# The decode-sample tile of the key/value projection in the attention block: plain fp32 matmuls spread over four PSUM quadrants

A Trainium2 kernel in raw Bass, reviewed for correctness before it was run.

## The reference

~~~python
import math
import jax, jax.numpy as jnp
from jax import lax
import numpy as np
D_MODEL = 1024
BATCH = 1
SEQ = 1024
DEPTH = 1
DEC_BATCH = 8
DEC_SEQ = 1
PAST_LEN = 1024
PAGE_SIZE = 128
GROUPS = ((128, 1), (512, 4), (2048, 16))
N_GROUPS = 3
HD_A = 64
H_G = D_MODEL // 256
A_QKV = N_GROUPS * 3 * H_G * HD_A
A_OUT = H_G * HD_A
Q_BLOCK = 128
ATTN_SCALE = HD_A ** -0.5
N_BUCKETS = 32
REL_MAX_DIST = 2048
HB = D_MODEL // 128
DK = 128
DV = 128
B_QK = HB * DK
B_V = HB * DV
CONV_W = 4
CONV_DIM = 2 * B_QK + B_V
CHUNK = 64
N_IN = A_QKV + CONV_DIM + B_V + 2 * HB + 2 * D_MODEL
SPLIT_IDX = [A_QKV, A_QKV + CONV_DIM, A_QKV + CONV_DIM + B_V, A_QKV + CONV_DIM + B_V + HB,
             A_QKV + CONV_DIM + B_V + 2 * HB, A_QKV + CONV_DIM + B_V + 2 * HB + D_MODEL]
D_FF = -(-8 * D_MODEL // (3 * 256)) * 256
EPS = 1e-6
kernel_name = "hybrid_dilated_attn_gated_deltanet_decode_step"
def _rms_norm(x, w):
    x32 = x.astype(jnp.float32)
    y = x32 * lax.rsqrt(jnp.mean(x32 * x32, axis=-1, keepdims=True) + EPS)
    return (y * w.astype(jnp.float32)).astype(x.dtype)
def _l2norm(t):
    t = t.astype(jnp.float32)
    return t * lax.rsqrt(jnp.sum(t * t, axis=-1, keepdims=True) + EPS)
def _t5_bucket(dist):
    max_exact = N_BUCKETS // 2
    d = np.maximum(dist, 1).astype(np.float32)
    large = max_exact + (np.log(d / max_exact) / np.log(REL_MAX_DIST / max_exact)
                         * (N_BUCKETS - max_exact)).astype(np.int32)
    large = np.minimum(large, N_BUCKETS - 1)
    return np.where(dist < max_exact, dist, large).astype(np.int32)
def _dilated_attention(q_list, kv_list, rel_bias):
    B, L = q_list[0].shape[:2]
    qb = min(Q_BLOCK, L)
    n_blk = -(-L // qb)
    pad = n_blk * qb - L
    q_pad = [jnp.pad(q, ((0, 0), (0, pad), (0, 0), (0, 0))) for q in q_list]
    biases = []
    for g, (win, dil) in enumerate(GROUPS):
        bucket = _t5_bucket(np.arange(win // dil + 1) * dil)
        biases.append(rel_bias[bucket][:, g * H_G:(g + 1) * H_G].T.astype(jnp.float32))
    def block(b):
        start = b * qb
        i = start + jnp.arange(qb)
        outs, lses = [], []
        for g, (win, dil) in enumerate(GROUPS):
            kv = kv_list[g]
            l_tot = kv.shape[1]
            lb = l_tot - L
            n_keys = win // dil + 1
            idx = lb + i[:, None] - dil * jnp.arange(n_keys)[None, :]
            valid = idx >= 0
            kv_sel = jnp.take(kv, jnp.clip(idx, 0, l_tot - 1), axis=1)
            qg = lax.dynamic_slice_in_dim(q_pad[g], start, qb, axis=1)
            s = (jnp.einsum('bqhd,bqjhd->bhqj', qg, kv_sel[:, :, :, 0]).astype(jnp.float32) * ATTN_SCALE
                 + biases[g][None, :, None, :])
            s = jnp.where(valid[None, None], s, -jnp.inf)
            m = jnp.max(s, axis=-1, keepdims=True)
            p = jnp.exp(s - m)
            den = jnp.sum(p, axis=-1, keepdims=True)
            o = jnp.einsum('bhqj,bqjhd->bqhd', (p / den).astype(kv.dtype), kv_sel[:, :, :, 1])
            outs.append(o.astype(jnp.float32))
            lses.append(jnp.transpose((m + jnp.log(den))[..., 0], (0, 2, 1)))
        wts = jax.nn.softmax(jnp.stack(lses), axis=0)
        o = jnp.einsum('gbqh,gbqhd->bqhd', wts, jnp.stack(outs))
        return o.astype(q_list[0].dtype)
    o = lax.map(block, jnp.arange(n_blk))
    o = jnp.moveaxis(o, 0, 1).reshape(B, n_blk * qb, H_G, HD_A)
    return o[:, :L]
def _causal_conv(x, buf, w):
    L = x.shape[1]
    xc = jnp.concatenate([buf.astype(x.dtype), x], axis=1)
    y = xc[:, 0:L] * w[0]
    for j in range(1, CONV_W):
        y = y + xc[:, j:j + L] * w[j]
    return jax.nn.silu(y), xc[:, -(CONV_W - 1):]
def _gated_delta_rule(q, k, v, g, beta, S0):
    f32 = jnp.float32
    B, L = q.shape[:2]
    C = min(CHUNK, L)
    n = -(-L // C)
    pad = n * C - L
    def prep(t):
        t = t.astype(f32)
        t = jnp.pad(t, [(0, 0), (0, pad)] + [(0, 0)] * (t.ndim - 2))
        t = t.reshape((B, n, C) + t.shape[2:])
        return jnp.moveaxis(t, 3, 1)
    q, k, v, g, beta = prep(q), prep(k), prep(v), prep(g), prep(beta)
    q = q * (DK ** -0.5)
    kb = k * beta[..., None]
    vb = v * beta[..., None]
    gc = jnp.cumsum(g, axis=-1)
    tril = jnp.tril(jnp.ones((C, C), dtype=bool))
    strict = jnp.tril(jnp.ones((C, C), dtype=bool), -1)
    decay = jnp.exp(jnp.where(tril, gc[..., :, None] - gc[..., None, :], -jnp.inf))
    A = jnp.where(strict, jnp.einsum('bhncd,bhnmd->bhncm', kb, k) * decay, 0.0)
    eye = jnp.eye(C, dtype=f32)
    T = lax.linalg.triangular_solve(A + eye, jnp.broadcast_to(eye, A.shape), left_side=True,
                                    lower=True, unit_diagonal=True)
    u = T @ vb
    w = T @ (kb * jnp.exp(gc)[..., None])
    attn = jnp.einsum('bhncd,bhnmd->bhncm', q, k) * decay
    def step(S, xs):
        q_c, k_c, u_c, w_c, attn_c, gc_c = xs
        v_new = u_c - w_c @ S
        o_c = (q_c * jnp.exp(gc_c)[..., None]) @ S + attn_c @ v_new
        g_last = gc_c[..., -1]
        S = (S * jnp.exp(g_last)[..., None, None]
             + jnp.einsum('bhck,bhcv->bhkv', k_c * jnp.exp(g_last[..., None] - gc_c)[..., None], v_new))
        return S, o_c
    xs = tuple(jnp.moveaxis(t, 2, 0) for t in (q, k, u, w, attn, gc))
    S, o = lax.scan(step, S0.astype(f32), xs)
    o = jnp.moveaxis(o, 0, 2).reshape(B, -1, n * C, DV)[:, :, :L]
    return jnp.transpose(o, (0, 2, 1, 3)), S
def _gated_rmsnorm(o, z, w):
    o32 = o.astype(jnp.float32)
    o32 = o32 * lax.rsqrt(jnp.mean(o32 * o32, axis=-1, keepdims=True) + EPS) * w.astype(jnp.float32)
    return o32 * jax.nn.silu(z.astype(jnp.float32))
def _layer(x, kv_bufs, S0, conv_buf, p, l):
    Bsz, L, _ = x.shape
    h = _rms_norm(x, p['norm_pre_mix'][l])
    proj = h @ p['w_in'][l]
    a_qkv, b_qkv, z, b_pre, a_pre, gate_a, gate_b = jnp.split(proj, SPLIT_IDX, axis=-1)
    a_qkv = a_qkv.reshape(Bsz, L, N_GROUPS, 3, H_G, HD_A)
    q_list = [a_qkv[:, :, g, 0] for g in range(N_GROUPS)]
    kv_new = [a_qkv[:, :, g, 1:] for g in range(N_GROUPS)]
    kv_all = [jnp.concatenate([kv_bufs[g].astype(x.dtype), kv_new[g]], axis=1) for g in range(N_GROUPS)]
    o_a = _dilated_attention(q_list, kv_all, p['rel_bias']).reshape(Bsz, L, A_OUT)
    conv_out, conv_new = _causal_conv(b_qkv, conv_buf, p['conv_w'][l])
    qd, kd, vd = jnp.split(conv_out, [B_QK, 2 * B_QK], axis=-1)
    qd = _l2norm(qd.reshape(Bsz, L, HB, DK))
    kd = _l2norm(kd.reshape(Bsz, L, HB, DK))
    vd = vd.reshape(Bsz, L, HB, DV)
    beta = jax.nn.sigmoid(b_pre.astype(jnp.float32))
    g = -jnp.exp(p['a_log'][l].astype(jnp.float32)) * jax.nn.softplus(
        a_pre.astype(jnp.float32) + p['dt_bias'][l].astype(jnp.float32))
    o_b, S = _gated_delta_rule(qd, kd, vd, g, beta, S0)
    o_b = _gated_rmsnorm(o_b, z.reshape(Bsz, L, HB, DV), p['norm_delta'][l]).reshape(Bsz, L, B_V).astype(x.dtype)
    mix = (jax.nn.sigmoid(gate_a) * (o_a @ p['w_branch_a'][l])
           + jax.nn.sigmoid(gate_b) * (o_b @ p['w_branch_b'][l]))
    x = x + _rms_norm(mix @ p['w_out'][l], p['norm_post_mix'][l])
    h = _rms_norm(x, p['norm_pre_ffn'][l])
    gt, up = jnp.split(h @ p['w_ffn_in'][l], 2, axis=-1)
    x = x + _rms_norm((jax.nn.silu(gt) * up) @ p['w_ffn_out'][l], p['norm_post_ffn'][l])
    return x, kv_new, S.astype(x.dtype), conv_new
def _trunk(x, kv_caches, S_cache, conv_cache, p, is_prompt):
    Bsz = x.shape[0]
    kv_out = [[] for _ in range(N_GROUPS)]
    S_out, conv_out = [], []
    for l in range(DEPTH):
        if is_prompt:
            bufs = [jnp.zeros((Bsz, 0, 2, H_G, HD_A), x.dtype) for _ in range(N_GROUPS)]
            S0 = jnp.zeros((Bsz, HB, DK, DV), jnp.float32)
            cb = jnp.zeros((Bsz, CONV_W - 1, CONV_DIM), x.dtype)
        else:
            bufs = [kv_caches[g][l] for g in range(N_GROUPS)]
            S0 = S_cache[l]
            cb = conv_cache[l]
        x, kv_new, S, cb_new = _layer(x, bufs, S0, cb, p, l)
        for g, (win, _) in enumerate(GROUPS):
            rows = kv_new[g]
            kv_out[g].append(rows[:, -min(win, rows.shape[1]):] if is_prompt else rows)
        S_out.append(S)
        conv_out.append(cb_new)
    return (x, jnp.stack(kv_out[0]), jnp.stack(kv_out[1]), jnp.stack(kv_out[2]),
            jnp.stack(S_out), jnp.stack(conv_out))
def setup_inputs(seed: int = 0) -> dict:
    key = jax.random.key(seed)
    ks = jax.random.split(key, 22)
    f32 = jnp.float32
    nrm = lambda k, shape: jax.random.normal(k, shape, f32)
    lens = [min(w, PAST_LEN) for (w, _) in GROUPS]
    dt = jnp.exp(jax.random.uniform(ks[12], (DEPTH, HB), f32, math.log(1e-3), math.log(1e-1)))
    return {
        'x_prompt': nrm(ks[0], (BATCH, SEQ, D_MODEL)),
        'x_sample': nrm(ks[1], (DEC_BATCH, DEC_SEQ, D_MODEL)),
        'cache_kv_w128': nrm(ks[2], (DEPTH, DEC_BATCH, lens[0], 2, H_G, HD_A)),
        'cache_kv_w512': nrm(ks[3], (DEPTH, DEC_BATCH, lens[1], 2, H_G, HD_A)),
        'cache_kv_w2048': nrm(ks[4], (DEPTH, DEC_BATCH, lens[2], 2, H_G, HD_A)),
        'state_delta': 0.1 * nrm(ks[5], (DEPTH, DEC_BATCH, HB, DK, DV)),
        'state_conv': nrm(ks[6], (DEPTH, DEC_BATCH, CONV_W - 1, CONV_DIM)),
        'rel_bias': 0.5 * nrm(ks[7], (N_BUCKETS, N_GROUPS * H_G)),
        'norm_pre_mix': 1.0 + 0.02 * nrm(ks[8], (DEPTH, D_MODEL)),
        'w_in': nrm(ks[9], (DEPTH, D_MODEL, N_IN)) * D_MODEL ** -0.5,
        'conv_w': nrm(ks[10], (DEPTH, CONV_W, CONV_DIM)) * CONV_W ** -0.5,
        'a_log': jnp.log(jax.random.uniform(ks[11], (DEPTH, HB), f32, 1.0, 16.0)),
        'dt_bias': dt + jnp.log(-jnp.expm1(-dt)),
        'norm_delta': 1.0 + 0.02 * nrm(ks[13], (DEPTH, DV)),
        'w_branch_a': nrm(ks[14], (DEPTH, A_OUT, D_MODEL)) * A_OUT ** -0.5,
        'w_branch_b': nrm(ks[15], (DEPTH, B_V, D_MODEL)) * B_V ** -0.5,
        'w_out': nrm(ks[16], (DEPTH, D_MODEL, D_MODEL)) * D_MODEL ** -0.5,
        'norm_post_mix': 1.0 + 0.02 * nrm(ks[17], (DEPTH, D_MODEL)),
        'norm_pre_ffn': 1.0 + 0.02 * nrm(ks[18], (DEPTH, D_MODEL)),
        'w_ffn_in': nrm(ks[19], (DEPTH, D_MODEL, 2 * D_FF)) * D_MODEL ** -0.5,
        'w_ffn_out': nrm(ks[20], (DEPTH, D_FF, D_MODEL)) * D_FF ** -0.5,
        'norm_post_ffn': 1.0 + 0.02 * nrm(ks[21], (DEPTH, D_MODEL)),
    }
def reference(x_prompt, x_sample, cache_kv_w128, cache_kv_w512, cache_kv_w2048, state_delta, state_conv,
              rel_bias, norm_pre_mix, w_in, conv_w, a_log, dt_bias, norm_delta, w_branch_a, w_branch_b,
              w_out, norm_post_mix, norm_pre_ffn, w_ffn_in, w_ffn_out, norm_post_ffn):
    p = {'rel_bias': rel_bias, 'norm_pre_mix': norm_pre_mix, 'w_in': w_in, 'conv_w': conv_w,
         'a_log': a_log, 'dt_bias': dt_bias, 'norm_delta': norm_delta, 'w_branch_a': w_branch_a,
         'w_branch_b': w_branch_b, 'w_out': w_out, 'norm_post_mix': norm_post_mix,
         'norm_pre_ffn': norm_pre_ffn, 'w_ffn_in': w_ffn_in, 'w_ffn_out': w_ffn_out,
         'norm_post_ffn': norm_post_ffn}
    y_prompt, kv128_p, kv512_p, kv2048_p, delta_p, conv_p = _trunk(
        x_prompt, None, None, None, p, True)
    y_sample, kv128_s, kv512_s, kv2048_s, delta_s, conv_s = _trunk(
        x_sample, (cache_kv_w128, cache_kv_w512, cache_kv_w2048), state_delta, state_conv, p, False)
    return (y_prompt, y_sample, kv128_p, kv512_p, kv2048_p, delta_p, conv_p,
            kv128_s, kv512_s, kv2048_s, delta_s, conv_s)
_drawn_inputs = setup_inputs
def setup_inputs(seed=0):
    import zlib
    import numpy as np
    out = dict(_drawn_inputs(seed))
    spreads = {}
    factors = {'norm_delta': 3.446, 'norm_post_mix': 3.485, 'norm_pre_ffn': 3.508, 'norm_post_ffn': 4.752}
    for name, (base, spread) in spreads.items():
        noise = np.random.default_rng([zlib.crc32(name.encode()), seed]).standard_normal(out[name].shape)
        drawn = base * np.exp(spread * noise) if base else spread * noise
        out[name] = __import__('jax').numpy.asarray(drawn.astype(out[name].dtype))
    for name, factor in factors.items():
        out[name] = (out[name] * factor).astype(out[name].dtype)
    return out
~~~

## The kernel before

This version passed the check below.

Parts that the change does not touch are left out, as marked.

~~~python
import math
from contextlib import ExitStack
import concourse.bass as bass
from concourse import mybir
FP = mybir.dt.float32
FR = mybir.dt.float32r
ACT = mybir.ActivationFunctionType
ALU = mybir.AluOpType
AX = mybir.AxisListType
P = 128
D = 1024
L = 1024
NS = 8
NT = L // P
T = L + NS
KT = D // P
NG, HA, HD = 3, 4, 64
HB, DK = 8, 128
LEVELS = 3
SUB = 16
NB = P // SUB
FF = 2816
FT = FF // P
TP = 1056
CUTS = (slice(0, 352), slice(352, 704), slice(704, T))
WIDE = tuple(c.stop - c.start for c in CUTS)
A_QKV = NG * 3 * HA * HD
# ... lines 28 to 31 left out
EPS = 1e-6
CS = 28
# ... lines 34 to 51 left out
def build(nc, a, o):
    ctx = ExitStack()
    with ctx:
        n_names = [0]
        def sb(stack, name, shape, dt=FP):
            return stack.enter_context(nc.sbuf_tensor(name, shape, dt))
        def right(stack, name, shape, dt=FP):
            return stack.enter_context(nc.sbuf_tensor(name, shape, dt, side="right"))
        def pb(stack, name):
            return stack.enter_context(nc.psum_tensor(name, [P, 512], FP))
        live = []
        def sem(name):
            n_names[0] += 1
            live.append(nc.alloc_semaphore(name=f"{name}_{n_names[0]}"))
            return live[-1]
        def pool_sem(name):
            n_names[0] += 1
            return nc.alloc_semaphore(name=f"{name}_{n_names[0]}")
# ... lines 70 to 74 left out
        def dram(name, shape):
            return nc.dram_tensor(name, shape, FP, kind="Internal").ap()
# ... lines 77 to 81 left out
        diff_scr = dram("diff_scr", (NT // 2, P, FT // 2, P))
        act_s_scr = dram("act_s_scr", (2, P, FT // 2, NS))
        bias_row = dram("bias_row", (NG * HA, 3 * P))
        bias_scr = dram("bias_scr", (NG * HA, P, 3 * P))
        right(ctx, "edge", [P, 24])
        early = ExitStack()
        xT_hi = sb(early, "xT_hi", [P, KT, TP], FR)
        xT_lo = sb(early, "xT_lo", [P, KT, TP], FR)
        ident = sb(early, "ident", [P, P])
        norm_dv = sb(early, "norm_dv", [P, 1])
        conv_new = sb(early, "conv_new", [P, 24, 3 + NS])
        ident_ones = sb(early, "ones", [P, P])
        banks = [pb(ctx, f"bank{i}") for i in range(8)]
        stat = sb(early, "stat", [P, 2, 4])
        def norm_buffers(s):
            rows = [right(s, f"rows{j}", [P, D]) for j in range(2)]
            normed = [right(s, f"normed{j}", [P, D]) for j in range(2)]
            return rows, normed, right(s, "sq", [P, D]), right(s, "wrow", [P, D])
        def norm_steps(row_tile, weight, memory):
            rows, normed, sq, wrow = memory
            loaded = [ev("loaded"), ev("loaded")]
            const, squared = sem("const"), [ev("squared", 3, -1), ev("squared", 3, -1)]
            made = [ev("made", 1, -1), ev("made", 1, -1)]
            turned = [ev("turned", 2, -1), ev("turned", 2, -1)]
            hi_done = [ev("hi", 2), ev("hi", 2)]
            lo_done = [ev("lo", 2, -1), ev("lo", 2, -1)]
            eps, ident_ld = sem("eps"), sem("ident_ld")
            def at(t):
                return t // 2, t % 2, P if t < NT else NS
            def load_weight(sp):
                sp.dma_start(wrow[:], weight.partition_broadcast(P)).then_inc(const, 16)
            def load(sp, t):
                i, j, n = at(t)
                sp.wait_ge(made[j].sem, made[j].at(i, 0))
                sp.dma_start(rows[j][:n], row_tile(t)).then_inc(loaded[j].sem, 16)
            def act_begin(act):
                start(act, 1, *(e.sem for e in squared))
# ... lines 119 to 136 left out
            def split_hi(act, t):
                i, j, n = at(t)
                for half in range(2):
                    act.wait_ge(turned[j].sem, turned[j].at(i, half + 1))
                    src = banks[2 * j + half][:].rearrange("p (k c) -> p k c", k=4)[:, :, :n]
                    nc.scalar.activation(
                        xT_hi[:, 4 * half:4 * half + 4, bass.ds(t * P, n)], src,
                        ACT.Copy).then_inc(hi_done[j].sem, 1)
            def dve_begin(v):
                start(v, 1, *(e.sem for e in made + lo_done))
                nc.vector.memset(stat[:, :, 3:4], EPS).then_inc(eps, 1)
                nc.vector.memset(ident_ones[:], 1.0)
                v.wait_ge(const, 16)
            def center(v, t):
                i, j, n = at(t)
                v.wait_ge(squared[j].sem, squared[j].at(i, 3))
                v.wait_ge(turned[j].sem, turned[j].at(i, 0))
                nc.vector.scalar_tensor_tensor(normed[j][:n], rows[j][:n], stat[:n, j, 2:3],
                                               wrow[:n], ALU.mult, ALU.mult).then_inc(made[j].sem, 1)
            def split(v, t):
                i, j, n = at(t)
                for half in range(2):
                    v.wait_ge(hi_done[j].sem, hi_done[j].at(i, half + 1))
                    src = banks[2 * j + half][:].rearrange("p (k c) -> p k c", k=4)[:, :, :n]
                    cols = (slice(None), slice(4 * half, 4 * half + 4), bass.ds(t * P, n))
                    nc.vector.tensor_tensor(xT_lo[cols], src, xT_hi[cols].bitcast(FP),
                                            ALU.subtract).then_inc(lo_done[j].sem, 1)
            def pe_begin(pe):
                start(pe, 1, *(e.sem for e in turned))
                pe.wait_ge(ident_ld, 16)
            def turn(pe, t):
                i, j, n = at(t)
                pe.wait_ge(made[j].sem, made[j].at(i))
                for half in range(2):
                    pe.wait_ge(lo_done[j].sem, lo_done[j].at(i, half - 1) if half else lo_done[j].at(i, 0))
                    for k in range(4):
                        last = nc.tensor.transpose(banks[2 * j + half][:, k * P:k * P + n],
                                                   normed[j][:n, (4 * half + k) * P:(4 * half + k + 1) * P],
                                                   ident[:n, :n])
                    last.then_inc(turned[j].sem, 1)
            def made_columns(pe, t, half):
                i, j, _ = at(t)
                pe.wait_ge(lo_done[j].sem, lo_done[j].at(i, half + 1))
            return (load_weight, load, act_begin, act_ready, stats, split_hi, dve_begin, center, split, pe_begin, turn,
                    made_columns)
        xs = a["x_sample"].rearrange("b s d -> (b s) d")
        xp = a["x_prompt"][0]
        def beta_buffers(s):
# ... lines 185 to 199 left out
        oa_s = sb(oa_stack, "oa_s", [P, 2, NS]); qT_s = sb(oa_stack, "qT_s", [P, NG, 2, NS])
        def split_weights_hi(act, dst, src):
            return nc.scalar.activation(dst, src, ACT.Copy)
        def split_lo(v, dst, src, hi):
            return nc.vector.tensor_tensor(dst, src, hi.bitcast(FP), ALU.subtract)
        def passes(out, stat_hi, stat_lo, mov_hi, mov_lo, start, stop):
            nc.tensor.matmul(out, stat_lo, mov_hi, start=start, stop=False)
            nc.tensor.matmul(out, stat_hi, mov_lo, start=False, stop=False)
            return nc.tensor.matmul(out, stat_hi, mov_hi, start=False, stop=stop)
        w_in = a["w_in"][0].rearrange("(k p) n -> p k n", p=P)
        def beta_decay_steps(memory, s):
            raw, w, ch, x, t, lnb, tri = memory
            hi, lo = w[:, :, :16], w[:, :, 16:]
            par, ea = sb(s, "ba_par", [P, 2, HB]), sb(s, "ba_ea", [P, HB])
# ... lines 214 to 224 left out
            def pe_first(pe):
                pe.wait_ge(sp_lo, 1)
                for g in range(3):
                    c = CUTS[g]
                    for k in range(KT):
                        nc.tensor.matmul(banks[g][:32, :WIDE[g]], w[:, k], xT_hi[:, k, c], start=k == 0, stop=False)
                        last = nc.tensor.matmul(banks[g][:16, :WIDE[g]], hi[:, k], xT_lo[:, k, c],
                                                start=False, stop=k == KT - 1)
                    last.then_inc(pj, 1)
# ... lines 234 to 325 left out
        HS = HD + 2
        att_stack = ExitStack()
        kv_s = sb(att_stack, "kv_s", [NS, NG, 2 * HA * HD])
        kvs_scr = dram("kvs_scr", (NS, NG, 2, HA * HD))
        MX, DEN = HA * HD + HA, HA * HD
        def key_rows(g, t):
            if g == 0:
                return lambda x: x[:, t * P:(t + 1) * P]
            if g == 1:
                c, n = t // 2, t % 2
                return lambda x: x[:, c + 4 * P * n:c + 4 * P * n + 4 * P - 3:4]
            return lambda x: x[:, t:L - NT + t + 1:NT]
        def dram_rows(g, t, x):
            if g == 0:
# ... lines 340 to 373 left out
        def attention_block(used, begun, hd, hd_keys, hd_rest):
            with ExitStack() as s:
                KV, Q = 2 * HA * HD, HA * HD
                with ExitStack() as weights:
                    kv_hi = right(weights, "a_kv_hi", [P, KT, KV], FR); q_hi = right(weights, "a_q_hi", [P, KT, Q], FR)
                    with ExitStack() as place:
                        kv_raw = right(place, "a_kv_raw", [P, KT, KV]); q_raw = right(place, "a_q_raw", [P, KT, Q])
                    kv_lo = right(weights, "a_kv_lo", [P, KT, KV], FR); q_lo = right(weights, "a_q_lo", [P, KT, Q], FR)
                    with ExitStack() as place:
                        norm_memory = norm_buffers(place)
                    kv1, kT1 = right(weights, "a_kv1", [P, NT, KV]), right(weights, "a_kT1", [P, 2, L])
                    right(weights, "a_rest", [P, 32])
# ... lines 386 to 400 left out
                tile_done = [ev("tile_done", 3, 1) for j in range(2)]
                group = [ev("group", 6, 2) for g in range(2)]
                evac = [ev("evac", 6, 2) for g in range(3)]
                cn, k_ld = ev("cn", 3), [sem("sa_k") for _ in range(2)]
                begun.extend([conv_ld, own_ld, *wld, *k_ld, cn.sem, *(e.sem for e in whi + wlo + tile_done + group + evac)])
                kv0, kT0 = sb(s, "a_kv0", [P, NT, KV]), sb(s, "a_kT0", [P, 2, L])
                older = len(live)
                with ExitStack() as place:
                    (bias_load, bias_store, bias_products, bias_copies, bias_taken, bias_spread,
                     bias_over) = bias_steps(place)
                (beta_load, beta_pe, beta_turn, beta_sums, beta_act1, beta_act, beta_act2, beta_act3, beta_dve1, beta_dve2,
                 beta_dve3, beta_over) = beta_decay_steps(beta_memory, s)
                used.extend(live[older:])
                kv2, kT2 = (kv0, kv1), (kT0, kT1)
                qT = sb(s, "a_qT", [P, 2, T])
                bias = sb(s, "a_bias", [P, HA, 2 * P])
                sc = [sb(s, f"a_sc{j}", [P, HA, 2 * P]) for j in range(2)]
                pT = sb(s, "a_pT", [P, HA * 2 * P])
                os_ = sb(s, "a_os", [P, 2, HA * HS]); nm = sb(s, "a_nm", [P, 2, HA])
                N = dict(kv_hi=1, kv_lo=1, q_hi=1, q_lo=1, kvd=9, kv_ev=9, ktd=8, kt_ev=8, qd=6, q_ev=6, qs=1,
                         sd=8, st=16, mx=8, nm=8, ex=8, ptd=8, pt_ev=8, pv=8, oe=8)
                E = {k: ev("a_" + k, n) for k, n in N.items()}
                kv_ld, q_ld, bld = sem("a_kv_ld"), sem("a_q_ld"), sem("a_bld")
                kv_first, kv_half, kv_half_lo = sem("a_kv_first"), sem("a_kv_half"), sem("a_kv_half_lo")
                kvo = [sem("a_kvo") for _ in range(NG)]
                oso = [sem("a_oso") for _ in range(2)]
                KVO = (3, 6, 10)
                done = sums(NT * [KT + 1])
                SPLIT_Q = 4
                AHEAD = NG - 1
                older = len(live)
                (norm_weight, norm_load, norm_act, norm_ready, norm_stats, norm_hi, norm_dve, norm_center, norm_lo, norm_pe,
                 norm_turn, norm_made) = norm_steps(lambda t: xs if t == NT else xp[t * P:(t + 1) * P],
                                                    a["norm_pre_mix"][0], norm_memory)
                used.extend(live[older:])
                block = s.enter_context(nc.Block())
                def inc(ins, name):
                    ins.then_inc(E[name].sem, 1)
                def wt(eng, name, g, k):
                    if E[name].at(g, k) > 0:
                        eng.wait_ge(E[name].sem, E[name].at(g, k))
                @block.gpsimd
                def _(pool):
                    wt(pool, "pv", 0, 1)
                    wt(pool, "ex", 0, 2)
                    wt(pool, "oe", 0, 1)
                    pool.wait_ge(oso[0], 16)
                    for x in used:
                        pool.sem_clear(x)
                HEAD_COLUMNS = (CONV0, CONV0 + D, CONV0 + 2 * D)
                PER_TILE = 4
                early_bank = (7, 3)
# ... lines 453 to 473 left out
                def head_steps(pe):
                    for n in range(3):
                        m, g, j, u = at_tile(n)
                        for k in range(KT):
# ... lines 478 to 483 left out
                            c = CUTS[g]
                            last = passes(banks[early_bank[n % 2]][:, :WIDE[g]], w_hi[j][:, k], w_lo[j][:, k],
                                          xT_hi[:, k, c], xT_lo[:, k, c], k == 0, k == KT - 1)
                        last.then_inc(group[g].sem if g < 2 else tile_done[j].sem, 1)
                def head_read_out(act, n):
# ... lines 489 to 509 left out
                def _(sp):
                    def load(g, part):
                        c0 = g * 3 * HA * HD
                        if part == "kv":
                            wt(sp, "kvd", g, 0)
                            sp.dma_start(kv_raw[:], w_in[:, :, c0 + Q:c0 + Q + KV]).then_inc(kv_ld, 16)
                        else:
                            wt(sp, "qd", g, 0)
                            sp.dma_start(q_raw[:], w_in[:, :, c0:c0 + Q]).then_inc(q_ld, 16)
                    def first_kv(half, loaded):
                        sp.dma_start(kv_raw[:, half], w_in[:, half, Q:Q + KV]).then_inc(loaded, 16)
                    norm_load(sp, 0)
                    norm_weight(sp)
# ... lines 523 to 535 left out
                    for g in range(NG):
# ... lines 537 to 539 left out
                        out = o[("kv128_p", "kv512_p", "kv2048_p")[g]][0, 0].rearrange("r s h d -> r (s h d)")
                        kv = kv2[g % 2]
                        for t in range(NT + 1):
                            if t == NT:
                                wt(sp, "kv_ev", g, t + 1)
                                dst = o[("kv128_s", "kv512_s", "kv2048_s")[g]][0, :, 0].rearrange("b s h d -> b (s h d)")
                                sp.dma_start(dst, kv_s[:, g]).then_inc(kvo[g], 16)
                                sp.dma_start(kvs_scr[:, g].rearrange("b s c -> b (s c)"), kv_s[:, g]).then_inc(kvo[g], 16)
                            elif g == 2:
                                wt(sp, "kv_ev", g, t + 1)
                                sp.dma_start(dram_rows(2, t, out), kv[:, t]).then_inc(kvo[g], 16)
                            elif (g == 0 and t == NT - 1):
                                wt(sp, "kv_ev", g, t + 1)
                                sp.dma_start(out, kv[:, t]).then_inc(kvo[g], 16)
                            elif g == 1 and t % 2:
                                wt(sp, "kv_ev", g, t + 1)
                                sp.dma_start(out[t // 2::4], kv[:, t]).then_inc(kvo[g], 16)
                        if g + 1 < NG:
# ... lines 558 to 585 left out
                            wt(sp, "ex", g, t + 1)
                            sp.dma_start(dram_rows(g, t, att_scr[g]),
                                         os_[:, t % 2]).then_inc(oso[t % 2], 16)
                    for j in range(2):
                        sp.wait_ge(oso[j], NG * NT // 2 * 16)
                    for g in range(NG):
                        sp.wait_ge(kvo[g], KVO[g] * 16)
                @block.tensor
                def _(pe):
                    def turn_keys(g, t):
                        wt(pe, "kv_ev", g, t + 1)
                        wt(pe, "kt_ev", g, t)
                        for m in range(2):
                            last = nc.tensor.transpose(banks[7][:, m * P:(m + 1) * P],
                                                       kv2[g % 2][:, t, m * P:(m + 1) * P], ident[:])
                        inc(last, "ktd")
                    def kv_steps(g):
                        for t in range(NT + 1):
                            n = P if t < NT else NS
                            sel = key_rows(g, t) if t < NT else (lambda x: x[:, L:T])
                            for k in range(KT):
                                yield t * KT + k + 1
                                if g == 0 and t == 0:
                                    if k == 0:
                                        pe.wait_ge(kv_half_lo, 1)
                                        bias_taken(pe)
                                    if k == 4:
                                        wt(pe, "kv_lo", g, 1)
                                if g == 0 and k % 4 == 0:
                                    norm_made(pe, t, k // 4)
                                if k == 0:
                                    if g:
                                        wt(pe, "kv_lo", g, 1)
                                    wt(pe, "q_ev", g, 0)
                                    wt(pe, "kv_ev", g, max(t - 1, 0))
                                last = passes(banks[5 + t % 2][:n, :], sel(xT_hi[:, k]), sel(xT_lo[:, k]),
                                              kv_hi[:, k], kv_lo[:, k], k == 0, k == KT - 1)
                                if k == 1 and t >= 2:
                                    turn_keys(g, t - 2)
                            inc(last, "kvd")
                        yield (NT + 1) * KT + 2
                        turn_keys(g, NT - 1)
                    def scores(g, t):
                        wt(pe, "st", g, 2 * t - 2 if g == AHEAD and t else 2 * t)
                        ks = blocks(g, t)
                        sel = key_rows(g, t)
                        for h in range(HA):
                            m, r = h // 2, 64 * (h % 2)
                            dst = banks[h % 2][:, m * 256 + 256 - P * len(ks):m * 256 + 256]
                            if g == AHEAD:
                                dst = banks[5 * (t % 2) + h % 2][:, P * m:P * m + P]
                            last = nc.tensor.matmul(dst, sel(qT[r:r + 64, m]),
                                                    kT2[g % 2][r:r + 64, m, ks[0] * P:(t + 1) * P],
                                                    start=True, stop=True)
                        inc(last, "sd")
                    def q_part(g):
                        wt(pe, "q_lo", g, 1)
                        wt(pe, "kv_ev", g, 9); wt(pe, "kt_ev", g, 8)
                        for m in range(2):
                            if g == 0 and m == 1:
                                beta_turn(pe)
                            for c in range(3):
# ... lines 648 to 651 left out
                                for k in range(KT):
                                    last = passes(banks[5 + c][:, :WIDE[c]], q_hi[:, k, m * P:(m + 1) * P],
                                                  q_lo[:, k, m * P:(m + 1) * P], xT_hi[:, k, cs], xT_lo[:, k, cs],
                                                  k == 0, k == KT - 1)
                                inc(last, "qd")
# ... lines 657 to 662 left out
                    def tile(g, t, fill):
# ... lines 664 to 685 left out
                        for h in range(HA):
                            for b, kt_ in enumerate(blocks(g, t)):
                                last = nc.tensor.matmul(banks[4][:, h * P:(h + 1) * P],
                                                        pT[:, (h * nk + b) * P:(h * nk + b + 1) * P],
                                                        kv2[g % 2][:, kt_, 256 + (h // 2) * P:256 + (h // 2 + 1) * P],
                                                        start=(b == 0), stop=(b == nk - 1))
                        inc(last, "pv")
# ... lines 693 to 706 left out
                def _(act):
                    nc.scalar.preload_act_table_set("natural_log_exp_and_others")
                    def split_kv(g):
                        act.wait_ge(kv_ld, (g + 1) * 16)
                        wt(act, "kvd", g, 0)
                        inc(nc.scalar.activation(kv_hi[:], kv_raw[:], ACT.Copy), "kv_hi")
                    def split_q(g):
                        act.wait_ge(q_ld, (g + 1) * 16)
                        wt(act, "qd", g, 0)
                        inc(nc.scalar.activation(q_hi[:], q_raw[:], ACT.Copy), "q_hi")
                    def exps(g, t):
                        wt(act, "nm", g, t + 1)
                        nk = len(blocks(g, t))
                        for h in range(HA):
                            x = sc[t % 2][:, h, (2 - nk) * P:]
                            last = nc.scalar.activation(x, x, ACT.Exp, bias=nm[:, t % 2, h:h + 1],
                                                        accum_out=os_[:, t % 2, DEN + h:DEN + h + 1])
                        inc(last, "ex")
                    def kv_steps(g):
                        for t in range(NT + 1):
                            yield (t + 1) * KT
                            if t == 0 and g >= 2:
                                act.wait_ge(kvo[g - 2], KVO[g - 2] * 16)
                            wt(act, "pv", max(g - 1, 0), 0)
                            wt(act, "kvd", g, t + 1)
                            dst = kv2[g % 2][:, t] if t < NT else kv_s[:, g]
                            inc(nc.scalar.activation(dst, banks[5 + t % 2][:P if t < NT else NS, :], ACT.Copy), "kv_ev")
                    def q_part(g):
                        wt(act, "sd", g, 0)
                        wt(act, "qs", g, 0)
                        for n in range(6):
                            wt(act, "qd", g, n + 1)
                            c = n % 3
                            inc(nc.scalar.activation(qT[:, n // 3, CUTS[c]], banks[5 + c][:, :WIDE[c]],
                                                     ACT.Copy), "q_ev")
                            if n == 2 and g == 0:
                                beta_act2(act)
                            if n == 3 and g + 1 < NG:
                                split_kv(g + 1)
                        wt(act, "q_ev", g, 6)
                        inc(nc.scalar.activation(qT_s[:, g], qT[:, :, L:], ACT.Copy), "qs")
                        if g == 0:
                            beta_act3(act)
                        exps(g, 0)
                    def tile(g, t, fill):
# ... lines 752 to 780 left out
                    act.wait_ge(kv_first, 16)
                    nc.scalar.activation(kv_hi[:, :4], kv_raw[:, :4], ACT.Copy).then_inc(kv_half, 1)
                    norm_stats(act, 1)
                    norm_hi(act, 0)
                    act.wait_ge(kv_ld, 16)
                    inc(nc.scalar.activation(kv_hi[:, 4:], kv_raw[:, 4:], ACT.Copy), "kv_hi")
                    for t in range(1, NT + 1):
                        first.upto((t - 1) * KT)
# ... lines 789 to 800 left out
                def _(v):
                    def out_copy(g, t):
                        wt(v, "pv", g, t + 1)
                        for e in range(2):
                            src = banks[4][:].rearrange("p (m e w) -> p m e w", m=2, e=2)[:, :, e, 64 * e:64 * e + 64]
                            dst = os_[:, t % 2, :DEN].rearrange("p (m e w) -> p m e w", m=2, e=2)[:, :, e]
                            last = nc.vector.tensor_copy(dst, src)
                        inc(last, "oe")
                    def split_kv(g):
                        wt(v, "kv_hi", g, 1)
                        inc(split_lo(v, kv_lo[:], kv_raw[:], kv_hi[:]), "kv_lo")
                    def split_q(g):
                        wt(v, "q_hi", g, 1)
# ... lines 814 to 829 left out
                    def tile(g, t, fill):
# ... lines 831 to 834 left out
                        for e in range(2):
                            src = banks[e][:].rearrange("p (h k) -> p h k", h=2)[:, :, ks]
                            if g == AHEAD:
                                src = banks[5 * (t % 2) + e][:, :256].rearrange("p (m k) -> p m k", m=2)
                            inc(nc.vector.scalar_tensor_tensor(sc[t % 2][:, e::2, ks], src, HD ** -0.5,
                                                               bias[:, e::2, ks], ALU.mult, ALU.add), "st")
                        wt(v, "st", g, 2 * t + 2)
# ... lines 842 to 859 left out
                    v.wait_ge(kv_half, 1)
                    split_lo(v, kv_lo[:, :4], kv_raw[:, :4], kv_hi[:, :4]).then_inc(kv_half_lo, 1)
                    norm_center(v, 1)
                    norm_lo(v, 0)
# ... lines 864 to 1046 left out
        def ffn_block(w_gate, w_up, first_hi, first_lo, raw, sums, after):
# ... lines 1048 to 1050 left out
            FIRST_AT = 3
# ... lines 1052 to 1296 left out
        def last_rows(weight, norm_w, resid, resid_s, out, out_s, w_raw, st_raw, st0):
            KC, SLOTS = FT // 2, 4
            P1, P2, P5, P6, P4, P7, P3 = range(7)
            TILES, ROWS = 28, NT // 2
            PARTS = ((0, 1, 2), (3, 4, 5), (6, 7, 8), (9, 10))
# ... lines 1302 to 1332 left out
            def run(products_over, banks_over, stores_over):
                with ExitStack() as s:
# ... lines 1335 to 1367 left out
                    def halves(f):
                        return (c21[:, f], c22[:, f]) if f < ROWS else (c11[:, f - ROWS], c12[:, f - ROWS])
                    def row_tile(f):
                        return ROWS + f if f < ROWS else f - ROWS
                    def bank_of(p, i):
# ... lines 1373 to 1421 left out
                    def on_sync(sp):
# ... lines 1423 to 1442 left out
                        def residual(f):
                            if f >= 2:
                                sp.wait_ge(made[f % 2], 2 * (f // 2))
                            sp.dma_start(xr[f % 2][:], resid(row_tile(f))).then_inc(x_ld[f % 2], 16)
                        def store(f):
                            for h in range(2):
                                sp.wait_ge(made[f % 2], 2 * (f // 2) + h + 1)
                                sp.dma_start(out(row_tile(f))[:, half[h]], halves(f)[h]).then_inc(stored[f % 2], 16)
                        products_over(sp)
                        for k in range(SLOTS, KC):
# ... lines 1453 to 1760 left out
            return run, first_weights, first_rows, first_hi, first_lo
        def row_start(name, weight, src_scr, w_raw, w0, st_raw, st_hi, st_lo):
            w_ld = [sem("r_wld") for _ in range(4)]; w_hid, w_lod = sem("r_whi"), sem("r_wlo")
            st_ld = [sem("r_stld") for _ in range(2)]
# ... lines 1765 to 1770 left out
            def rows(sp):
                for j in range(2):
                    sp.dma_start(st_raw[j][:, :KT - 1], src[:, :KT - 1, j * P:(j + 1) * P]).then_inc(st_ld[j], 16)
            def w0_hi(act):
                act.wait_ge(w_ld[0], 16)
# ... lines 1776 to 1788 left out
        def row_block(name, src_scr, nk, chunks, weight, norm_w, resid, out, next_norm, w_raw, w0, st_raw, st_hi, st_lo,
# ... lines 1790 to 1794 left out
            with ExitStack() as s, nc.Block() as block:
# ... lines 1796 to 1815 left out
                USES = (NT // 2 + 1, NT // 2)
# ... lines 1817 to 2068 left out
        for x in norm_sems:
            nc.release_semaphore(x)
# ... lines 2071 to 2095 left out
        R = NS * HA
        NKEY = (P, P, 64)
        KEY_ROWS = (slice(0, P), slice(0, P), slice(64, P))
        VECTOR = dict(replicated=1, q_rows=3, q_split=5, own_products=6, self_made=7, merge=9, weighted=17,
                      k_used=16, gathered=22, scaled=23, top=24, maxed=25, inverse=26, probs=27, own_probs=28, diag=29,
                      p_copied=30, own_head=31, taken=32)
        Q_USED = (8, 18, 20)
        TENSOR = dict(q_turned=1, biased=2, spread=3, sc_turned=6, p_turned=7, self_spread=8, pv_done=9, o_turned=10)
        def sample_attention(s, v_c, k_c, vec, ten, exped):
# ... lines 2105 to 2199 left out
            def queries(v):
# ... lines 2201 to 2207 left out
                last.then_inc(vec, 1)
                nc.vector.tensor_copy(sel[:], ident[:NS, :NS]).then_inc(vec, 1)
                turned(v, "q_turned")
                nc.vector.memset(S[:], 0.0)
# ... lines 2212 to 2275 left out
        def merge_steps(s, vec, exped, f):
# ... lines 2277 to 2313 left out
            def rows(pool, t, x):
                def weight(g):
                    return f[:, g, t].unsqueeze(2).to_broadcast([P, HA, HD])
                y = merged[:, t].rearrange("p (h d) -> p h d", h=HA)
# ... lines 2318 to 2324 left out
                nc.gpsimd.tensor_tensor(of[0], of[0], weight(1), ALU.mult)
                nc.gpsimd.tensor_tensor(of[1], of[1], weight(2), ALU.mult).then_inc(row, 1)
                pool.wait_ge(row, 3 * t + 1)
                nc.gpsimd.tensor_tensor(y, y, of[0], ALU.add).then_inc(row, 1)
# ... lines 2329 to 2336 left out
        def heads_block(used):
# ... lines 2338 to 2388 left out
            E = {"cn": cn} | {k: ev(k, n, -1 if k in ("ob", "ssq", "s_oln", "s_add") else 0) for k, n in D1.items()}
# ... lines 2390 to 2396 left out
            GATES, CONVS = "ab", "qkv"
            STEPS = 3 * KT
            per_slot = [10, 2, 3, 3, 44, 4] + LEVELS * [6] + [4, 2] + NT * [4] + [18, 4]
            done = sums(per_slot)
            BASE, DIAG, INVERSE = 4, 5, 6
            APPLY, SCAN = INVERSE + LEVELS, INVERSE + LEVELS + 2
            TAIL = SCAN + NT
# ... lines 2404 to 2420 left out
            FIRST = 3
            PE_SPREAD, PE_SC, PE_P = (80, 88, 99), 112, 130
            V_SPREAD, V_SC, A_SC = (0, 70, 90), 109, 112
            OB_STEP = [66, 74, 82, 90, 98, 106, 114]
# ... lines 2425 to 2463 left out
            def project_act(act, h, prev):
# ... lines 2465 to 2538 left out
                if is_last(h):
                    for x in range(HB - 1):
                        yield OB_STEP[x]
                        act.wait_ge(conv_turned, 1)
                        act.wait_ge(ob_ld[x % 5], 16 * (x // 5 + 1))
                        split_weights_hi(act, xT_hi[:, x, :L], ob_buf[x % 5]).then_inc(ob_hi, 1)
            def project_dve(v, h, prev):
                kind, first, end, more = bounds(h)
# ... lines 2547 to 2602 left out
                if is_last(h):
# ... lines 2604 to 2614 left out
                    for x in range(HB - 1):
                        yield OB_STEP[x]
                        v.wait_ge(ob_hi, x + 1)
                        split_lo(v, xT_lo[:, x, :L], ob_buf[x % 5], xT_hi[:, x, :L]).then_inc(ob_lo, 1)
            def invert_base(eng, ops, i):
                eng.wait_ge(base_out, 16 * i + 16)
# ... lines 2621 to 2776 left out
            def recur_act(act, i, fill):
# ... lines 2778 to 2842 left out
                if i == HB - 1:
                    for b in range(2):
                        cs = slice(512 * b, 512 * b + 512)
                        wt(act, "ob", i, b + 1)
                        split_weights_hi(act, xT_hi[:, HB - 1, cs], ob_out[:, cs]).then_inc(ob_hi, 1)
                    wt(act, "s_ob", i, 1)
                    split_weights_hi(act, xT_hi[:, :, L:T], ob_s[:]).then_inc(ob_hi, 1)
                    return
                wt(act, "ob", i, 2)
                act.dma_start(ob_scr[bass.ds(i, 1)].rearrange("o p t -> (o p) t")[:, :L],
                              ob_out).then_inc(out_dma, 16)
            def recur_dve(v, i, fill):
# ... lines 2855 to 2992 left out
                if i == HB - 1:
                    for b in range(2):
                        cs = slice(512 * b, 512 * b + 512)
                        v.wait_ge(ob_hi, HB + b)
                        split_lo(v, xT_lo[:, HB - 1, cs], ob_out[:, cs], xT_hi[:, HB - 1, cs]).then_inc(ob_lo, 1)
                    v.wait_ge(ob_hi, HB + 2)
                    split_lo(v, xT_lo[:, :, L:T], ob_s[:], xT_hi[:, :, L:T]).then_inc(ob_lo, 1)
            with nc.Block() as block:
                @block.sync
# ... lines 3002 to 3121 left out
        for x in att_sems:
            nc.release_semaphore(x)
# ... lines 3124 to 3147 left out
        for x in heads_sems:
            nc.release_semaphore(x)
            live.remove(x)
        def rows_of(prompt, sample):
            def get(t):
                return sample if isinstance(t, int) and t == NT else prompt[bass.ds(t * P, P)]
# ... lines 3154 to 3225 left out
_INS = ["x_prompt", "x_sample", "cache_kv_w128", "cache_kv_w512", "cache_kv_w2048", "state_delta", "state_conv",
        "rel_bias", "norm_pre_mix", "w_in", "conv_w", "a_log", "dt_bias", "norm_delta", "w_branch_a", "w_branch_b",
        "w_out", "norm_post_mix", "norm_pre_ffn", "w_ffn_in", "w_ffn_out", "norm_post_ffn"]
_OUTS = [("y_prompt", (1, L, D)), ("y_sample", (NS, 1, D)),
# ... lines 3230 to 3233 left out
def kernel(**inputs):
# ... lines 3235 to 3241 left out
    for name, x in given.items():
        arrays[f"in_{name}"] = x
        a[name] = nc.dram_tensor(f"in_{name}", x.shape, FP, kind="ExternalInput").ap()
    for name, shape in _OUTS:
        o[name] = nc.dram_tensor(f"out_{name}", shape, FP, kind="ExternalOutput").ap()
# ... lines 3247 to 3250 left out
~~~

## The change

The eight decode rows used to go through the same three-pass hi/lo product as the prompt tiles, with a 512-column moving operand. The change keeps an unsplit fp32 copy of the normalised sample columns in `x_sample`. For tile `t == NT` it multiplies that copy by the unsplit weights in `kv_raw`, as four 128-column products that land in the four partition quadrants of bank 5, so they can share the PE array. ScalarE then gathers the four pieces into `kv_s`.

~~~diff
--- before.py
+++ after.py
@@ -96,9 +96,9 @@
         def norm_buffers(s):
             rows = [right(s, f"rows{j}", [P, D]) for j in range(2)]
             normed = [right(s, f"normed{j}", [P, D]) for j in range(2)]
             return rows, normed, right(s, "sq", [P, D]), right(s, "wrow", [P, D])
-        def norm_steps(row_tile, weight, memory):
+        def norm_steps(row_tile, weight, memory, sample):
             rows, normed, sq, wrow = memory
             loaded = [ev("loaded"), ev("loaded")]
             const, squared = sem("const"), [ev("squared", 3, -1), ev("squared", 3, -1)]
             made = [ev("made", 1, -1), ev("made", 1, -1)]
@@ -158,8 +158,10 @@
                 for half in range(2):
                     v.wait_ge(hi_done[j].sem, hi_done[j].at(i, half + 1))
                     src = banks[2 * j + half][:].rearrange("p (k c) -> p k c", k=4)[:, :, :n]
                     cols = (slice(None), slice(4 * half, 4 * half + 4), bass.ds(t * P, n))
+                    if t == NT:
+                        nc.vector.tensor_copy(sample[:, 4 * half:4 * half + 4], src)
                     nc.vector.tensor_tensor(xT_lo[cols], src, xT_hi[cols].bitcast(FP),
                                             ALU.subtract).then_inc(lo_done[j].sem, 1)
             def pe_begin(pe):
                 start(pe, 1, *(e.sem for e in turned))
@@ -415,8 +417,9 @@
                 qT = sb(s, "a_qT", [P, 2, T])
                 bias = sb(s, "a_bias", [P, HA, 2 * P])
                 sc = [sb(s, f"a_sc{j}", [P, HA, 2 * P]) for j in range(2)]
                 pT = sb(s, "a_pT", [P, HA * 2 * P])
+                x_sample = sb(s, "a_xs", [P, KT, NS])
                 os_ = sb(s, "a_os", [P, 2, HA * HS]); nm = sb(s, "a_nm", [P, 2, HA])
                 N = dict(kv_hi=1, kv_lo=1, q_hi=1, q_lo=1, kvd=9, kv_ev=9, ktd=8, kt_ev=8, qd=6, q_ev=6, qs=1,
                          sd=8, st=16, mx=8, nm=8, ex=8, ptd=8, pt_ev=8, pv=8, oe=8)
                 E = {k: ev("a_" + k, n) for k, n in N.items()}
@@ -430,9 +433,9 @@
                 AHEAD = NG - 1
                 older = len(live)
                 (norm_weight, norm_load, norm_act, norm_ready, norm_stats, norm_hi, norm_dve, norm_center, norm_lo, norm_pe,
                  norm_turn, norm_made) = norm_steps(lambda t: xs if t == NT else xp[t * P:(t + 1) * P],
-                                                    a["norm_pre_mix"][0], norm_memory)
+                                                    a["norm_pre_mix"][0], norm_memory, x_sample)
                 used.extend(live[older:])
                 block = s.enter_context(nc.Block())
                 def inc(ins, name):
                     ins.then_inc(E[name].sem, 1)
@@ -600,10 +603,9 @@
                                                        kv2[g % 2][:, t, m * P:(m + 1) * P], ident[:])
                         inc(last, "ktd")
                     def kv_steps(g):
                         for t in range(NT + 1):
-                            n = P if t < NT else NS
-                            sel = key_rows(g, t) if t < NT else (lambda x: x[:, L:T])
+                            sel = key_rows(g, t) if t < NT else None
                             for k in range(KT):
                                 yield t * KT + k + 1
                                 if g == 0 and t == 0:
                                     if k == 0:
@@ -617,9 +619,15 @@
                                     if g:
                                         wt(pe, "kv_lo", g, 1)
                                     wt(pe, "q_ev", g, 0)
                                     wt(pe, "kv_ev", g, max(t - 1, 0))
-                                last = passes(banks[5 + t % 2][:n, :], sel(xT_hi[:, k]), sel(xT_lo[:, k]),
+                                if t == NT:
+                                    for c in range(4):
+                                        last = nc.tensor.matmul(banks[5][32 * c:32 * c + NS, :P], x_sample[:, k],
+                                                                kv_raw[:, k, c * P:(c + 1) * P],
+                                                                start=k == 0, stop=k == KT - 1)
+                                    continue
+                                last = passes(banks[5 + t % 2][:], sel(xT_hi[:, k]), sel(xT_lo[:, k]),
                                               kv_hi[:, k], kv_lo[:, k], k == 0, k == KT - 1)
                                 if k == 1 and t >= 2:
                                     turn_keys(g, t - 2)
                             inc(last, "kvd")
@@ -728,10 +736,15 @@
                             if t == 0 and g >= 2:
                                 act.wait_ge(kvo[g - 2], KVO[g - 2] * 16)
                             wt(act, "pv", max(g - 1, 0), 0)
                             wt(act, "kvd", g, t + 1)
-                            dst = kv2[g % 2][:, t] if t < NT else kv_s[:, g]
-                            inc(nc.scalar.activation(dst, banks[5 + t % 2][:P if t < NT else NS, :], ACT.Copy), "kv_ev")
+                            if t < NT:
+                                last = nc.scalar.activation(kv2[g % 2][:, t], banks[5 + t % 2][:], ACT.Copy)
+                            else:
+                                for c in range(4):
+                                    last = nc.scalar.activation(kv_s[:, g, c * P:(c + 1) * P],
+                                                                banks[5][32 * c:32 * c + NS, :P], ACT.Copy)
+                            inc(last, "kv_ev")
                     def q_part(g):
                         wt(act, "sd", g, 0)
                         wt(act, "qs", g, 0)
                         for n in range(6):
~~~

## The check

The check is the build for the chip, then a run in the instruction-level simulator with its race detector on. The run must end, and the outputs must be finite and agree with the reference within bounds. The ways it can end:

A. it passes
B. a data race: two accesses to the same memory (SBUF, PSUM or DRAM) that nothing orders, a PSUM bank conflict among them
C. a semaphore race: a wait that different increments can meet, or an increment or clear that is not ordered with a wait and can change what the wait sees
D. deadlock or hang: instructions wait on each other for ever, whether the build finds the cycle, the simulator stops, or the run times out
E. NaN or inf turns up in an output or on the way
F. wrong values: finite, but they differ from the reference by more than the check allows
G. a read of memory that was never written or still holds another tile's data, or an access out of bounds
H. the build refuses the kernel: no space, an operand or instruction that the hardware rules do not allow, or a check of the builder such as low-precision accumulation
I. the chip stops the program with an error

## The review, before the run

**Control flow of the PE generator `kv_steps` (least trusted).** The new branch for `t == NT` ends in `continue`, which moves on to the next `k`. Below it in the same loop body stands `if k == 1 and t >= 2: turn_keys(g, t - 2)`.

- Before the change, `t = 2..8` gave `turn_keys` for key tiles 0..6, and the call after the loop, `turn_keys(g, NT - 1)`, gave tile 7. That is eight `ktd` increments, as `N` declares (`ktd=8, kt_ev=8`).
- Now only `t = 2..7` reach the call. Tiles 0..5 are turned, and tile 6 is never turned.
- The next call is `turn_keys(g, 7)`. It begins with `wt(pe, "kv_ev", g, t + 1)`, which asks for 8 and is met, and then `wt(pe, "kt_ev", g, t)`, which asks for 7.
- `kt_ev` counts evacuations of bank 7, one per `ktd`. Its consumer is among the lines left out, but the totals match one for one, and a copy of a transpose has to wait for it. With six `ktd` increments, `kt_ev` stops at 6.
- TensorE therefore waits for `kt_ev >= 7`, while the evacuating engine waits for `ktd >= 7`. Only TensorE raises `ktd`, and it is blocked. This happens in group 0.
- Without that wait, `q_part` would still block on `wt(pe, "kt_ev", g, 8)`.

**`kv_raw` as a late operand.** `kv_raw` and `q_raw` live in a `place` stack that closes before `kv_lo` and `q_lo` are taken from the same right side. The sizes agree: 16 KiB for `kv_raw` and `kv_lo`, 8 KiB for `q_raw` and `q_lo`. So `kv_lo` occupies the bytes of `kv_raw`, and `split_lo(v, kv_lo[:], kv_raw[:], kv_hi[:])` works in place.

At `t == NT` the split is long done, so `kv_raw[:, k, ...]` yields the residual and not the weight. The sample keys and values would come out near zero. This is a second fault, of wrong values, hidden behind the hang. It is ordered, since PE has waited for `kv_half_lo` and `kv_lo`, so it is not a race.

**Reload of `kv_raw`.** The DMA for the next group waits `wt(sp, "kvd", g, 0)`, which is 9 per finished group. The sample tile's `kvd` comes after its last matmul. Safe.

**`x_sample`.** VectorE writes each half just before the `tensor_tensor` that raises `lo_done`. PE waits through `norm_made(pe, t, k // 4)` at `k = 0` and `k = 4` of group 0. The code already relies on an increment covering earlier instructions of the same engine, as in `out_copy`. The copy's source and destination are both `[P, 4, 8]`. Its bank read is covered by `hi_done` before it and `lo_done` after it. Safe.

**Bank 5.** The last reader before `t = 8` is the evacuation of `t = 6`, and `wt(pe, "kv_ev", g, 7)` covers it. The four interleaved groups each start at `k == 0` in their own 32-partition quadrant. The Trainium skill's PSUM page makes the cleared region bank by quadrant, so they do not disturb each other. Each 128-column fp32 output fits the bank.

**Evacuation.** ScalarE waits for `kvd` 9, reads partitions `32c:32c+8` and writes `kv_s[:, g, c*P:(c+1)*P]`. The last copy raises the single `kv_ev`, so that count stays at 9.

**Build.** Output starts of 0, 32, 64 and 96 are legal column-tile positions, and all operands are fp32. `x_sample` costs 256 bytes per partition. The total use cannot be settled with allocations left out, so a small chance of no space remains.

**Numerics.** Plain fp32 products with true weights would be accurate enough. The concern is only the aliased operand.

Chances: A 1%, B 2%, C 1%, D 86%, E 1%, F 4%, G 1%, H 4%, I 0%.

Forecast: D

## The result

The version read memory that it had not written, or went out of bounds.

~~~text
RuntimeError: Attempt to read data for sbuf tensor a_kv_raw (id: 34) accessed memory that's potentially conflicting with
  - a_kv_lo (line 59, 
~~~

## The repair

A later version passed the same check. Against the failing version:

~~~diff
--- before.py
+++ after.py
@@ -616,24 +616,27 @@
                                 if g == 0 and k % 4 == 0:
                                     norm_made(pe, t, k // 4)
                                 if k == 0:
                                     if g:
                                         wt(pe, "kv_lo", g, 1)
                                     wt(pe, "q_ev", g, 0)
                                     wt(pe, "kv_ev", g, max(t - 1, 0))
                                 if t == NT:
                                     for c in range(4):
-                                        last = nc.tensor.matmul(banks[5][32 * c:32 * c + NS, :P], x_sample[:, k],
-                                                                kv_raw[:, k, c * P:(c + 1) * P],
-                                                                start=k == 0, stop=k == KT - 1)
-                                    continue
-                                last = passes(banks[5 + t % 2][:], sel(xT_hi[:, k]), sel(xT_lo[:, k]),
-                                              kv_hi[:, k], kv_lo[:, k], k == 0, k == KT - 1)
+                                        cs = slice(c * P, (c + 1) * P)
+                                        dst = banks[5][32 * c:32 * c + NS, :P]
+                                        nc.tensor.matmul(dst, x_sample[:, k], kv_lo[:, k, cs].bitcast(FP),
+                                                         start=k == 0, stop=False)
+                                        last = nc.tensor.matmul(dst, x_sample[:, k], kv_hi[:, k, cs].bitcast(FP),
+                                                                start=False, stop=k == KT - 1)
+                                else:
+                                    last = passes(banks[5 + t % 2][:], sel(xT_hi[:, k]), sel(xT_lo[:, k]),
+                                                  kv_hi[:, k], kv_lo[:, k], k == 0, k == KT - 1)
                                 if k == 1 and t >= 2:
                                     turn_keys(g, t - 2)
                             inc(last, "kvd")
                         yield (NT + 1) * KT + 2
                         turn_keys(g, NT - 1)
                     def scores(g, t):
                         wt(pe, "st", g, 2 * t - 2 if g == AHEAD and t else 2 * t)
                         ks = blocks(g, t)
                         sel = key_rows(g, t)
~~~

## Why

**The aliased memory.** `kv_raw` and `q_raw` are allocated in a `place` stack that closes at once. The next allocations on the same right side are `kv_lo` and `q_lo`. Both key/value tiles are `[P, KT, KV]` of 4-byte elements, 8 × 512 × 4 = 16 KiB per partition, so `kv_lo` takes the bytes that `kv_raw` gave up.

The code uses this on purpose. `split_lo(v, kv_lo[:], kv_raw[:], kv_hi[:])` reads the raw weight and writes the residual over it. Once that instruction has run, the bytes belong to `kv_lo` until the next group's load writes `kv_raw` again.

**The new read.** The change adds one reader of `kv_raw`: the matmul operand `kv_raw[:, k, c * P:(c + 1) * P]` under `if t == NT:`. In group 0, TensorE waited for `kv_half_lo` at `t == 0`, `k == 0` and for `kv_lo` at `t == 0`, `k == 4`. Both halves of `kv_lo` have therefore been written long before tile 8.

The first matmul of tile 8 asks for `a_kv_raw` and finds bytes written as `a_kv_lo`. The tool says so: "Attempt to read data for sbuf tensor a_kv_raw (id: 34) accessed memory that's potentially conflicting with" "a_kv_lo (line 59,". Line 59, counted from the listing, is the `right` helper that allocates both tiles.

The older readers of `kv_raw` are the copies into `kv_hi` and the in-place splits. They stand unchanged in the version that passed. That leaves the new matmuls.

**The `continue`.** It skips `turn_keys(g, t - 2)` at `t == 8`, so key tile 6 is never turned. By the counts, `turn_keys(g, NT - 1)` would then wait for `kt_ev` 7, while only six `ktd` had been raised. That wait comes after all the tile-8 matmuls in TensorE's code order, so the refused read is met first. The hang itself is not run, and the engine that raises `kt_ev` is in lines left out.

**The repair.** Two matmuls now replace the one, with moving operands `kv_lo[:, k, cs].bitcast(FP)` and `kv_hi[:, k, cs].bitcast(FP)`. Both tiles are live at that point, and their sum restores the weight up to the rounding of the residual.

`start=k == 0` on the first and `stop=k == KT - 1` on the second keep each quadrant's sum one accumulation group. This cures the fault: the sample products no longer read `kv_raw` after its split, and they use the right weights. It does not merely silence the check.

Replacing `continue` with `else:` brings back the turn of key tile 6. It has nothing to do with the message, but by the counts the missing turn would have been the next fault. Naming `cs` and `dst` is only tidying.

**Not settled.** The message is cut off and names no instruction, so the matmul is found by elimination. No run shows the `continue` repaired without the operand, or the reverse.

## On a chip

On a chip the bytes at that address would hold the residual in place of the weight, so the sample rows' keys and values would be built from `kv_lo` alone and come out wrong with no error from the read itself. This rests on the code's allocation order and its in-place split; no chip run is shown, and by the counts the skipped key turn would also leave TensorE waiting.

## The review in hindsight

The review found the cause: `kv_lo` occupies the bytes of `kv_raw`, and the new matmul reads them after the split. It still chose D and gave G 1%.

The step that went wrong is "This is a second fault, of wrong values, hidden behind the hang." Two things were assumed there.

The first is the order. The blocked wait is in `turn_keys(g, NT - 1)`, which follows the whole loop over `t`. The reads of `kv_raw` stand inside that loop at `t == NT`, from `k == 0` on. Even the skipped turn belonged to `k == 1`, after the first of those reads. Placing both in TensorE's code order shows the read coming first.

The second is the kind of failure. The review asked what value the matmul would fetch and whether the access was ordered. It did not ask under which tensor's name the bytes were read. The simulator refuses a plain matmul's read through an SBUF tensor whose bytes another tensor has since written, so the outcome here is a refused read and never reaches a comparison of values.

The hang by the `continue` is sound by the counts, but it lies later.

## What to carry to other kernels

When a change gives an old buffer a new, later reader, find where that buffer's allocation scope closes and what takes its bytes next; an in-place split leaves the source name dead until it is loaded again. When two faults are found, place both in one engine's code order before saying which shows first. A plain matmul's read through the name of an SBUF tensor whose bytes another tensor has since written is refused by the simulator even when semaphores order it, so under this check it should not be counted as wrong values, although on a chip wrong values are what it would give where the old data was wanted, as here.
